# A change to a kernel

A Trainium2 kernel in raw Bass. Each change is traced through the code before it is run; then its result is given, and at the end why.

## The inputs

From the reference program:

~~~python
D_MODEL = 1024
BATCH = 1
SEQ = 1024
DEPTH = 1
HEAD_DIM = D_MODEL // 16
ATTN_HEADS = 6
ATTN_WIDTH = ATTN_HEADS * HEAD_DIM
ATTN_PATTERNS = ((128, 1), (512, 4), (2048, 16))
HEADS_PER_PATTERN = ATTN_HEADS // len(ATTN_PATTERNS)
CONV_GROUPS = 4
CONV_WIDTH = CONV_GROUPS * HEAD_DIM
CONV_TAPS = 31
LRU_HEADS = 6
LRU_WIDTH = LRU_HEADS * HEAD_DIM
LRU_CONV_TAPS = 4
LRU_C = 8.0
MIX_WIDTH = ATTN_WIDTH + CONV_WIDTH + LRU_WIDTH
D_FF = 4 * D_MODEL
RMS_EPS = 1e-6
LN_EPS = 1e-5
Q0 = 0
K0 = Q0 + ATTN_WIDTH
V0 = K0 + ATTN_WIDTH
CA0 = V0 + ATTN_WIDTH
CG0 = CA0 + CONV_WIDTH
LG0 = CG0 + CONV_WIDTH
LX0 = LG0 + LRU_WIDTH
IN_COLS = LX0 + LRU_WIDTH
DEPTH_2 = 2
N_META = 16
POOL_WIDTH = D_MODEL // 2
POOL_WINDOWS = (2, 4, 8, 16)
POOL_GROUPS = len(POOL_WINDOWS)
POOL_GROUP_DIM = POOL_WIDTH // POOL_GROUPS
N_HEADS = 8
QK_NOPE_DIM = 64
QK_ROPE_DIM = 32
QK_HEAD_DIM = QK_NOPE_DIM + QK_ROPE_DIM
V_HEAD_DIM = 64
MLA_WIDTH = N_HEADS * V_HEAD_DIM
KV_LORA_RANK = 256
def setup_inputs(seed=0):
    out = dict(first_inputs(seed))
    for name, value in second_inputs(seed + 1).items():
        if name != "x":
            out[name + "_2"] = value
    return out
def setup_inputs(seed=0):
    import zlib
    import numpy as np
    out = dict(_drawn_inputs(seed))
    spreads = {}
    factors = {'norm1_g': 5.015,
     'conv_dw_b': 4.877,
     'conv_ln_g': 7.251,
     'conv_ln_b': 8.0,
     'lru_ba': 8.0,
     'lru_bx': 8.0,
     'norm2_g': 3.235,
     'final_g': 2.85,
     'meta_tokens_2': 4.621,
     'norm_gain_2': 8.0,
     'pool_scale_2': 8.0,
     'q_a_norm_gain_2': 8.0,
     'kv_a_norm_gain_2': 8.0,
     'w_q_b_2': 2.707,
     'q_norm_gain_2': 8.0,
     'k_norm_gain_2': 8.0}
    for name, (base, spread) in spreads.items():
        noise = np.random.default_rng([zlib.crc32(name.encode()), seed]).standard_normal(out[name].shape)
        drawn = base * np.exp(spread * noise) if base else spread * noise
        out[name] = __import__('jax').numpy.asarray(drawn.astype(out[name].dtype))
    for name, factor in factors.items():
        out[name] = (out[name] * factor).astype(out[name].dtype)
    return out
~~~

## The kernel

This version passes the check below. Parts that the changes do not touch are left out, as marked.

~~~python
from contextlib import ExitStack
import numpy as np
import concourse.bass as bass
from concourse import mybir
F32 = mybir.dt.float32
F32R = mybir.dt.float32r
I32 = mybir.dt.int32
ALU = mybir.AluOpType
ACT = mybir.ActivationFunctionType
AX = mybir.AxisListType.X
P = 128
DM = 1024
KC = DM // P
T1 = 1024
META = 16
T2 = T1 + META
TP = 1044
TB = -(-TP // P)
# ... lines 19 to 21 left out
CUTS1 = (META, META + 512, T2)
CUTS2 = (0, 348, 696, TP)
CUTS_MID = (META, 348, 696, T2)
def own_columns(p, cuts):
    off = META if cuts == CUTS1 else 0
    return cuts[p] - off, cuts[p + 1] - off
EPS = 1e-6
RW = 1060
# ... lines 30 to 35 left out
FG = 4
# ... lines 37 to 54 left out
CONST_COLS = dict(ident=0, ones=128, ones96=256, causal=384, after=512, invcnt=640, meta=704)
NCONST = 720
def shape_constants():
# ... lines 58 to 65 left out
    for g, w in enumerate(POOLW):
# ... lines 67 to 85 left out
    def value(self, back=0):
        n = self.n - back
        return n if self.reg is None else self.reg * self.per + n
    def wait(self, eng, back=0):
# ... lines 90 to 107 left out
def build(nc, xT, metaT, pos, params, consts, bands, lru_w, wstream, outT):
    with ExitStack() as ctx:
        def sem(name):
            return ctx.enter_context(nc.semaphore(name))
# ... lines 112 to 120 left out
        X_, _ = place("residual", KC * TP)
# ... lines 122 to 126 left out
        C_, _ = place("shape_consts", NCONST)
        V_, _ = place("params", NPARAM)
        S_, _ = place("small", 64)
        R_, r_at = place("work", NR * RW)
        U_, _ = place("head_out", 384)
        F_, _ = place("ff_split", 8 * RW, F32R, offset=r_at)
        G_, _ = place("pool_split", 8 * RW, F32R, offset=r_at + 4 * 8 * RW)
        assert at[0] <= nc.sbuf_usable_end, (at[0], nc.sbuf_usable_end)
        X, Ah, Al = chunks(X_, KC, TP), chunks(Ah_, KC, TP), chunks(Al_, KC, TP)
        Wraw, Wh, Wl = chunks(Wraw_, 2, UW), chunks(Wh_, 2, UW), chunks(Wl_, 2, UW)
        R, F, G = chunks(R_, NR, RW), chunks(F_, 8, RW), chunks(G_, 8, RW)
        ident, ones = C_[:, 0:128], C_[:, 128:256]
        ones96 = C_[:, 256:384]
# ... lines 140 to 145 left out
        def values(h):
            o = 8 * RW + TB * P * (h % 2)
            return R_[:, o:o + TB * P].rearrange("p (t c) -> p t c", c=P)
        ring0 = 2 * TB * P
        def prob(k):
            o = 8 * RW + ring0 + QP * (k % PRING)
# ... lines 152 to 158 stand in the diff
        qb = tuple(X_[:, 4 * TP + QP * i:4 * TP + QP * i + QP] for i in range(2))
        qsq = tuple(X_[:, 4 * TP + QP * i:4 * TP + QP * i + QP] for i in (2, 3))
        rsk = (X_[:, 4 * TP + 4 * QP:4 * TP + 5 * QP], U_[:, 0:QP])
        kb = tuple(X_[:, 7 * TP + QP * i:7 * TP + QP * i + QP] for i in range(2))
# ... lines 163 to 179 left out
        ROUGH = [(i, p) for i in range(TB) for p in range(-(-min(P * (i + 1), TP) // 512))]
# ... lines 181 to 202 left out
        def rough_bank(i, p):
            return (ROUGH_USES.index((i, p))) % 2
# ... lines 205 to 208 left out
        acc = ctx.enter_context(nc.psum_tensor("acc", [P, 2, 3, 512], F32))
        aux = ctx.enter_context(nc.psum_tensor("aux", [P, 2, 512], F32))
        acc_q, acc_n = acc[:, 0, 0, :], acc[:, 0, 2, :]
        acc_s, acc_r = (acc[:, 1, 0, :], acc[:, 1, 1, :]), (acc[:, 0, 1, :], acc[:, 1, 2, :])
        spill_x = nc.dram_tensor("spill_x", (P, KC * TP), F32, kind="Internal").ap()
# ... lines 214 to 216 left out
        sems = {}
        for name in tuple(f"x_in{j}" for j in range(KC)) + tuple(f"reload{j}" for j in range(KC)) + (
# ... lines 219 to 228 left out
            "spilled", "m_spilled", "g_spilled", "g_spilled_late", "stored", "pos_in", "t_spilled", "t_in",
# ... lines 230 to 232 left out
            "rough_ready", "rough_max", "max_ready", "max_turned", "max_row",
            "s_ready", "p_in",
            "piece_done", "piece_free", "piece_squared", "piece_total", "piece_summed", "piece_scale",
            "piece_y", "piece_hi", "piece_lo",
            "gain_squared", "gain_root", "meta_squared", "meta_summed", "meta_scale", "weighed", "plain",
            "weighed_free", "plain_free", "x1_squared", "x1_total", "x1_summed", "x1_scale", "x1_done",
# ... lines 239 to 244 left out
        SPILL_ORDER = (2, 4, 5, 6, 7, 0, 1, 3)
        SPILLED = (16 * KC, 16 * KC + 16)
        NORM_ORDER = {
            2: (("add", 0), ("norm", 0, 0, 4), ("add", 1), ("norm", 0, 4, 6), ("norm", 0, 6, 8), ("norm", 1, 0, 8)),
            3: (("add", 0), ("norm", 0, 0, 3), ("add", 1), ("norm", 0, 3, 5), ("norm", 0, 5, 8), ("add", 2),
# ... lines 250 to 263 left out
        def _(sp):
            c = counts()
            sp.dma_start(C_[:], consts).then_inc(sems["consts_in"], 16)
# ... lines 267 to 281 left out
        def _(pool):
# ... lines 283 to 296 left out
            def split_loop(first, end):
                with pool.Fori(first // 2, end // 2) as i:
                    for s in range(2):
                        pool.wait_ge(w_in[s], i * 16 + 16)
                        pool.wait_ge(sems["unit_done"], i * 2 + (s - 1))
                        nc.gpsimd.tensor_tensor(S_[:, 62:63], C_[:, 128:129], C_[:, 128:129], ALU.add)
# ... lines 303 to 324 left out
        def _(pe):
# ... lines 326 to 334 left out
            def take_aux(s):
                aux_free[s].wait(pe)
                aux_free[s].step()
# ... lines 338 to 347 left out
            def matrix(s, ws, w0, ks, m, hi, lo, pieces, arrive=None, last=None):
                take(s)
                end = len(ks) - 1
                if arrive is None:
                    for j, k in enumerate(ks):
                        chunk_products(s, ws, w0, j, k, m, hi, lo, pieces, j == 0, False, (0, 1))
                    await_low()
                    for j, k in enumerate(ks):
                        ins = chunk_products(s, ws, w0, j, k, m, hi, lo, pieces, False, j == end, (2,))
                else:
                    await_low()
                    for j, k in enumerate(ks):
# ... lines 360 to 415 left out
            def sum_piece(p, cuts):
                a, b = own_columns(p, cuts)
                c["piece_total"].step()
                pe.wait_ge(sems["piece_total"], c["piece_total"].value())
                if p >= 2:
                    pe.wait_ge(sems["piece_scale"], c["piece_total"].value() - 2)
                nc.tensor.matmul(aux[:, p % 2, 0:b - a], ones, R[:, 8, a:b], start=True,
                                 stop=True).then_inc(sems["piece_summed"], 1)
# ... lines 424 to 430 left out
            def close_two(ws, pieces, cuts):
                n, w = pieces
                for p in range(n):
                    for s in range(2):
# ... lines 435 to 443 left out
                        else:
                            for k in range(KC):
# ... lines 446 to 448 left out
                                if s == 0 and k == 4:
                                    sum_piece(p - 1, cuts)
            def close_down(ws, cuts):
                n = len(cuts) - 1
# ... lines 453 to 455 left out
                for p in range(n):
                    a, b = cuts[p] - META, cuts[p + 1] - META
                    for s in range(2):
                        if p == 0:
                            take(s)
                        for k in range(FG):
                            for t, (wt, x) in enumerate(pairs):
# ... lines 463 to 470 left out
                            if p and s == 1 and k == 1:
                                sum_piece(p - 1, cuts)
            def open_two(ws, pieces, cuts):
# ... lines 474 to 487 left out
                begin(0, 0)
                for k in range(ahead):
                    arrived(0, k)
                    piece_products(0, ws[0], 0, w, k, k == 0, False, (0, 1))
# ... lines 492 to 498 stand in the diff
                    if k + ahead < KC:
# ... lines 500 to 505 stand in the diff
                for p in range(1, n):
                    for k in range(KC):
                        for s in range(2):
                            if k == 0:
# ... lines 510 to 515 left out
            def norm_sum(s, pieces, squares):
# ... lines 517 to 520 left out
                for p in range(n):
                    ins = nc.tensor.matmul(acc[:, s, p, 0:w], ones, squares[:, p * w:p * w + w],
# ... lines 523 to 534 left out
            for j in range(3):
                c["to_pe"].step()
                pe.wait_ge(sems["to_pe"], c["to_pe"].value())
                for s, col in ((0, 384), (1, 0)):
                    take(s)
                    for p in range(2):
                        ins = nc.tensor.matmul(acc[:, s, p, :], R[:, 17, col + 128 * j:col + 128 * j + 128],
# ... lines 542 to 547 left out
            for rnd in range(2):
# ... lines 549 to 551 left out
                for j in range(2):
                    src = X[:, 2 + j, :] if rnd == 0 else R[:, 2 + j, :]
                    for p in range(2):
                        ins = nc.tensor.matmul(acc[:, rnd, p, :], ones, src[:, p * 512:p * 512 + 512],
# ... lines 556 to 559 left out
            def scores(g, j, b):
# ... lines 561 to 563 left out
                for i in range(4):
                    t = 4 * b + i
                    bank = acc[:, b, i // 2, 256 * (i % 2):256 * (i % 2) + 256]
                    has = (t > 0) if g == 0 else (t % 2 == 1)
                    if g < 2:
                        kt = t - 1 if has else t
                        nc.tensor.matmul(bank[:, 0:128], q[rows, 128 * t:128 * t + 128],
                                         k[rows, 128 * kt:128 * kt + 128], start=True, stop=True)
                    ins = nc.tensor.matmul(bank[:, 128:256], q[rows, 128 * t:128 * t + 128],
                                           k[rows, 128 * t:128 * t + 128], start=True, stop=True)
                ins.then_inc(ready[b], 1)
            for g in range(3):
                for half in range(2):
                    take_aux(half)
                    for i in range(4):
                        t = 4 * half + i
                        ins = nc.tensor.transpose(aux[:, half, 128 * i:128 * i + 128],
                                                  R[:, 10 + 3 * g, 128 * t:128 * t + 128], ident)
                    ins.then_inc(aux_ready[half], 1)
                for j in range(2):
                    for b in range(2):
                        scores(g, j, b)
                    for b in range(2):
# ... lines 587 to 589 left out
                        for part in parts:
                            take_aux(part)
                            for i in range(4):
                                ins = nc.tensor.transpose(
                                    aux[:, part, 128 * i:128 * i + 128],
                                    X[:, 1 + b, 256 * i + 128 * part:256 * i + 128 * part + 128], ident)
# ... lines 596 to 613 left out
                        take_aux(0)
                        nc.tensor.matmul(aux[64 * j:64 * j + 64, 0, :], ones[:, 0:64], DG[:, 0:512],
# ... lines 616 to 619 left out
            close_two((1, 0), PIECES1, CUTS1)
            open_two((1, 0), PIECES1, CUTS1)
            def expand_group(first=False, last=False):
                for j in range(2 if first else 0, FG):
                    wide(j % 2, (j + 1) % 2, PIECES1)
                if last:
                    pe.wait_ge(sems["meta_squared"], 1)
                    take_aux(1)
                    for t in range(KC):
                        ins = nc.tensor.matmul(aux[:, 1, 0:META], ones, R[:, 17, META * t:META * t + META],
# ... lines 630 to 650 left out
            ws0 = N_UNITS1 % 2
            for l in range(LAYERS):
                u = [ws0]
                def ws():
# ... lines 655 to 670 stand in the diff
                    c["f_ready"].step()
                    pe.wait_ge(sems["f_ready"], c["f_ready"].value())
                    matrix(j % 2, w, j * 128, [j], P, G, G[:, 4:8, :], PIECES2, None,
                           None if j < 3 else sems["unit_done"])
# ... lines 675 to 715 left out
                def query_part(g, pc, part):
# ... lines 717 to 720 left out
                    for j in (2 * part, 2 * part + 1):
                        if g == 0 and pc == 0:
                            pe.wait_ge(sems["a_ready"], a_count + j + 3)
                        for t, (wt, x) in enumerate(((Wh, Ah), (Wh, Al), (Wl, Ah))):
# ... lines 725 to 745 left out
                def turn_values(g, pc):
# ... lines 747 to 749 left out
                    for i in range(3):
                        c0 = min(P * (3 * pc + i), LASTQ)
                        ins = nc.tensor.transpose(acc_n[:, 64 * i:64 * i + 64], R[64:128, 16, c0:c0 + P],
                                                  ident[64:128, 64:128])
                    ins.then_inc(sems["v_turned"], 1)
                    n_free[0] = (sems["v_in"], k)
                def rough_scores(h, i, p):
                    qh, kh = F[:, 4 * (h % 2) + Q0, :], F[:, 4 * (h % 2) + K0, :]
                    n = min(512, min(P * (i + 1), TP) - 512 * p)
                    bank = rough_bank(i, p)
                    if r_free[bank] is not None:
                        pe.wait_ge(*r_free[bank])
# ... lines 762 to 765 left out
                    ins = nc.tensor.matmul(acc_r[bank][:, 0:n], qh[:, min(P * i, LASTQ):min(P * i, LASTQ) + P],
                                           kh[:, 512 * p:512 * p + n], start=True, stop=not diag)
                    if diag:
                        o = P * i - 512 * p
                        ins = nc.tensor.matmul(acc_r[bank][:, o:n], ident_r, causal_r[:, P - n + o:P],
                                               start=False, stop=True)
                    ins.then_inc(sems["rough_ready"], 1)
                    r_free[bank] = (sems["rough_max"], rough_no(l, h, i, p))
                def turn_maxima(h, pc):
                    bank = turn_bank(pc)
                    if r_free[bank] is not None:
                        pe.wait_ge(*r_free[bank])
                    if pc:
                        pe.wait_ge(sems["max_ready"], 2 * (l * MH + h) + pc)
                    else:
                        pe.wait_ge(sems["rough_max"], rough_no(l, h, 2, 0))
# ... lines 782 to 788 stand in the diff
                def scores(h, n):
                    f0 = 4 * (h % 2)
                    q2 = (F[:, f0 + Q0, :], F[:, f0 + Q0 + 1, :])
                    k2 = (F[:, f0 + K0, :], F[:, f0 + K0 + 1, :])
# ... lines 793 to 801 left out
                    for j, lo, w in tiles:
# ... lines 803 to 806 left out
                        for m, (kt, qt) in enumerate(((0, 0), (0, 1), (1, 0))):
                            ins = nc.tensor.matmul(out, k2[kt][:, c0:c0 + P], q2[qt][:, lo:lo + w],
                                                   start=m == 0, stop=(m == 2 and not diag))
                        if diag:
                            n_ = min(P, w)
                            ins = nc.tensor.matmul(out[:, 0:n_], ident_r, after_r[:, P - n_:P],
                                                   start=False, stop=True)
                    ins.then_inc(sems["s_ready"], 1)
                def weigh_values(h, n):
# ... lines 816 to 824 left out
                    for t, lo, w in tiles:
                        end = n in ENDS and t == tiles[-1][0]
                        ins = nc.tensor.matmul(aux[:, b % 2, lo - QP * pc:lo - QP * pc + w], values(h)[:, t, :],
# ... lines 828 to 884 left out
                for bank in range(2):
                    pe.wait_ge(*r_free[bank])
# ... lines 887 to 907 left out
        def _(act):
# ... lines 909 to 914 left out
            def do(ins, name="act_step"):
                ins.then_inc(sems[name], 1)
                c[name].step()
# ... lines 918 to 931 left out
            def square(src, j, slots, part=lambda t: t):
# ... lines 933 to 935 left out
                to = slots[0 if j == 0 else 1 + j % 2]
                do(nc.scalar.activation(part(to), src, ACT.Square), "sq_ready")
# ... lines 938 to 943 left out
            def norm_stats(src, n, width, pieces, s, slots, rs, dim, eps, arrive):
                for j in range(n):
                    arrive(j)
                    square(src(j), j, [t[:, 0:width] for t in slots])
                norm_scale(width, pieces, s, rs, dim, n)
            def norm_pieces(cuts, root=None):
                n = len(cuts) - 1
# ... lines 951 to 959 left out
                for at, step in enumerate(NORM_ORDER[n]):
                    p = step[1]
                    cols, own = slice(cuts[p], cuts[p + 1]), slice(*own_columns(p, cuts))
                    if step[0] == "add":
                        for s in range(2):
# ... lines 965 to 969 left out
                            do(nc.scalar.activation(sq[s][:, own], X[:, KC - 2 + s, cols], ACT.Square,
# ... lines 971 to 977 left out
                    if at in NORM_SCALE_AFTER[n]:
                        p = NORM_SCALE_AFTER[n].index(at)
                        own = slice(*own_columns(p, cuts))
                        c["piece_summed"].step()
                        act.wait_ge(sems["piece_summed"], c["piece_summed"].value())
                        do(nc.scalar.activation(R[:, 10, own], aux[:, p % 2, 0:cuts[p + 1] - cuts[p]], ACT.Ln,
                                                scale=1.0 / DM,
                                                bias=eps_col(EPS, P) if root is None else S_[:, 59:60]))
                        after()
                        do(nc.scalar.activation(R[:, 10, own], R[:, 10, own], ACT.Exp, scale=-0.5), "piece_scale")
            def eps_col(eps, rows):
                col = 60 if eps == 1e-6 else 61
                return S_[0:rows, col:col + 1]
# ... lines 991 to 996 left out
            do(nc.scalar.activation(S_[:, 6:9], V_[:, PARAM_COLS["lam"]:PARAM_COLS["lam"] + 3], ACT.Abs))
            after()
            do(nc.scalar.activation(S_[:, 6:9], S_[:, 6:9], ACT.Exp, scale=-1.0))
            after()
            do(nc.scalar.activation(S_[:, 6:9], S_[:, 6:9], ACT.Ln, bias=1.0), "to_dve")
# ... lines 1002 to 1024 left out
            for n, what in enumerate(z_order):
# ... lines 1026 to 1037 left out
                else:
# ... lines 1039 to 1043 left out
                    else:
                        u = 512 // d
                        to = slot.rearrange("p (r u) -> p u r", r=d)
                        for p in range(2):
                            ins = copy(to[:, u * p:u * p + u, :],
# ... lines 1049 to 1076 left out
            for g in range(3):
                for half in range(2):
# ... lines 1079 to 1082 left out
                    do(copy(X[:, 0, 512 * half:512 * half + 512], aux[:, half, :]), f"aux_free{half}")
                for j in range(2):
# ... lines 1085 to 1087 left out
                    def exps(b):
# ... lines 1089 to 1091 left out
                        for i in range(4):
                            do(nc.scalar.activation(X[:, 1 + b, 256 * i + lo:256 * i + hi],
                                                    X[:, 1 + b, 256 * i + lo:256 * i + hi], ACT.Exp,
                                                    bias=S_[:, 16 + 4 * b + i:17 + 4 * b + i],
                                                    accum_out=S_[:, 24 + 4 * b + i:25 + 4 * b + i]))
                        after()
                        do(nc.scalar.activation(S_[:, 32 + 4 * b:36 + 4 * b], S_[:, 24 + 4 * b:28 + 4 * b],
# ... lines 1099 to 1101 left out
                    for b in range(2):
                        if not (g == 0 and j == 0 and b == 0):
                            act.wait_ge(ready[1 - b].sem, ready[1 - b].value())
                        for part in ((0, 1) if g < 2 else (1,)):
                            aux_ready[part].step()
                            act.wait_ge(aux_ready[part].sem, aux_ready[part].value())
                            do(copy(X[:, 3, 512 * part:512 * part + 512], aux[:, part, :]), f"aux_free{part}")
# ... lines 1109 to 1150 left out
            norm_pieces(CUTS1)
# ... lines 1152 to 1170 left out
            do(nc.scalar.activation(S_[:, 0:8], S_[:, 0:8], ACT.Ln, bias=eps_col(EPS, P)))
            after()
            do(nc.scalar.activation(S_[:, 0:8], S_[:, 0:8], ACT.Exp, scale=0.5), "gain_root")
            do(nc.scalar.activation(R[:, 17, 0:KC * META].rearrange("p (c t) -> p c t", c=KC), X[:, :, 0:META],
                                    ACT.Square), "meta_squared")
            rectify()
            act.wait_ge(sems["meta_summed"], 1)
            do(nc.scalar.activation(R[:, 17, 128:128 + META], aux[:, 1, 0:META], ACT.Ln, scale=1.0 / DM,
# ... lines 1179 to 1182 left out
            def gain_root(j):
                return S_[:, j:j + 1]
            mid = slice(META, T2)
            act.wait_ge(sems["gain_root"], 1)
            for j in range(KC - 2):
# ... lines 1188 to 1196 left out
                do(nc.scalar.activation((R[:, 8, mid], R[:, 9, mid], R[:, 12, mid])[0 if j == 0 else 1 + j % 2],
                                        X[:, j, mid], ACT.Square, scale=gain_root(j)), "weighed")
                if j > 2:
                    act.wait_ge(sems["plain_free"], j - 2)
                do(nc.scalar.activation((R[:, 16, mid], R[:, 13, mid], R[:, 14, mid])[0 if j == 0 else 1 + j % 2],
                                        X[:, j, mid], ACT.Square), "plain")
            def by_signal(j):
                c["to_act"].step()
                act.wait_ge(sems["to_act"], c["to_act"].value())
            for l in range(LAYERS):
                last = l == LAYERS - 1
# ... lines 1208 to 1214 stand in the diff
                        square(X[:, j, :], j, [t[:, 0:TP] for t in SQ])
                    norm_pieces(CUTS2)
                    act.dma_start(spill_x, X_[:]).then_inc(sems["spilled"], 16)
                act.wait_ge(sems["t_spilled"], 16)
                def residual_scale():
                    act.wait_ge(sems["x1_summed"], 1)
                    for p in range(2):
                        do(nc.scalar.activation(R[:, 13, CUTS1[p]:CUTS1[p + 1]], aux[:, p, :], ACT.Ln,
                                                scale=1.0 / DM, bias=eps_col(EPS, P)), f"aux_free{p}")
                    c["aux_free1"].wait(act)
                    do(nc.scalar.activation(R[:, 13, mid], R[:, 13, mid], ACT.Exp, scale=-0.5), "x1_scale")
                for j in range(4):
                    await_unit(j % 2)
                    if j == 0:
                        by_signal(0)
# ... lines 1230 to 1239 stand in the diff
                    do(nc.scalar.activation(cut(R[:, 4 + j, :], PIECES2), acc_view(j % 2, PIECES2),
                                            ACT.Sigmoid), "to_dve")
                    free[j % 2].step()
                for j in range(4):
# ... lines 1244 to 1269 left out
                do(nc.scalar.activation(cut(X[rr, 6, :], PIECES2), acc_view(0, PIECES2, rr), ACT.Square), "to_dve")
# ... lines 1271 to 1290 left out
                def reload(to, src, j):
                    act.dma_start(to, src[:, TP * j:TP * j + TP]).then_inc(sems[f"reload{j}"], 16)
                def key_value_evict(g, pc):
# ... lines 1294 to 1296 left out
                    do(nc.scalar.activation(X[top, 6, c0:c0 + w], acc_n[top, 0:w], ACT.Square), "k_squared")
# ... lines 1298 to 1301 left out
                def query_squares(g, pc):
# ... lines 1303 to 1310 left out
                    do(nc.scalar.activation(qsq[k % 2][:, 0:w], acc_q[:, 0:w], ACT.Square), "q_squared")
# ... lines 1312 to 1340 left out
                def maximum_row(h, pc):
# ... lines 1342 to 1344 left out
                    do(copy(F[32:33, 4 * (h % 2) + Q0, c0:c0 + w], acc_r[turn_bank(pc)][32:33, 0:w]), "max_row")
# ... lines 1346 to 1354 left out
                def inverse_sums(h, pc):
# ... lines 1356 to 1360 left out
                    do(nc.scalar.activation(u, aux[64:128, k % 2, 0:piece_width(pc)], ACT.Ln))
# ... lines 1362 to 1413 left out
                act.wait_ge(sems["spilled"], SPILLED[l])
                for j in range(KC):
                    by_signal(0)
                    reload(X[:, j, :], spill_x, j)
# ... lines 1418 to 1423 left out
        def _(dve):
# ... lines 1425 to 1431 left out
            def do(ins, name="dve_step"):
                ins.then_inc(sems[name], 1)
                c[name].step()
                c[name].wait(dve)
# ... lines 1436 to 1450 left out
            def norm_pieces(cuts, gain, down=False):
                n = len(cuts) - 1
                sq, total = (R[:, 9, :], R[:, 12, :]), R[:, 8, :]
                y = (R[:, 11, :], R[:, 18, :])
                for step in NORM_ORDER[n]:
                    p = step[1]
                    cols, own = slice(cuts[p], cuts[p + 1]), slice(*own_columns(p, cuts))
                    if step[0] == "add":
                        for s in range(2):
# ... lines 1460 to 1467 left out
                            do(vec.tensor_tensor(x, acc[:, s, p, 0:cuts[p + 1] - cuts[p]], x, ALU.add),
                               "piece_free" if p < n - 1 else f"free{s}")
                        for s in range(2):
                            c["piece_squared"].step()
                            dve.wait_ge(sems["piece_squared"], c["piece_squared"].value())
                            do(vec.tensor_tensor(total[:, own], total[:, own], sq[s][:, own], ALU.add),
                               "piece_total" if s else "dve_step")
# ... lines 1475 to 1480 left out
                    if step[2] == 0:
                        c["piece_scale"].step()
                        dve.wait_ge(sems["piece_scale"], c["piece_scale"].value())
# ... lines 1484 to 1527 left out
            def convolve(out, src, taps, w, b, name):
                do(vec.tensor_scalar(out, src[:, 0:T1], V_[:, w:w + 1], b, ALU.mult, ALU.add))
                for k in range(1, taps):
                    do(vec.scalar_tensor_tensor(out, src[:, k:k + T1], V_[:, w + k:w + k + 1], out,
                                                ALU.mult, ALU.add), name if k == taps - 1 else "dve_step")
# ... lines 1533 to 1538 left out
            def conv_taps(t0, t1):
                for t in range(t0, t1):
                    j, k = divmod(t, CONV_TAPS)
                    out, w = X[:, 2 + j, 0:T1], PARAM_COLS["cdw"] + CONV_TAPS * j + k
                    if k == 0:
                        do(vec.tensor_scalar(out, R[:, j, 0:T1], V_[:, w:w + 1], param("cdb", j), ALU.mult, ALU.add))
                    else:
                        do(vec.scalar_tensor_tensor(out, R[:, j, k:k + T1], V_[:, w:w + 1], out,
                                                    ALU.mult, ALU.add))
# ... lines 1548 to 1553 left out
            for j in range(3):
# ... lines 1555 to 1557 left out
                do(vec.tensor_scalar(X[:, 1, full], X[:, 7, full], S_[:, 9 + j:10 + j], None, ALU.mult), "to_act")
# ... lines 1559 to 1566 left out
                do(vec.scalar_tensor_tensor(R[:, 2, full], X[:, 1, full], 1.0, R[:, 2, full], ALU.add, ALU.mult),
# ... lines 1568 to 1572 left out
                do(vec.tensor_tensor_scan(X[:, 1, full], R[:, 18, full], X[:, 0, full], 0.0, ALU.mult, ALU.add))
# ... lines 1574 to 1576 left out
            do(vec.tensor_copy(S_[:, 40:41], S_[:, 60:61]), "to_pe")
# ... lines 1578 to 1585 left out
            for j in range(2):
                do(vec.scalar_tensor_tensor(cut(X[:, 2 + j, :], PIECES1), acc_view(0, PIECES1), -1.0 / 256,
                                            cut(X[:, 2 + j, :], PIECES1), ALU.mult, ALU.add),
# ... lines 1589 to 1596 left out
            for j in range(2):
                y = X[:, 2 + j, full]
                do(vec.scalar_tensor_tensor(y, y, param("clg", j), R[:, 4, full], ALU.mult, ALU.mult))
                do(vec.tensor_scalar(y, y, param("clb", j), None, ALU.add), "to_act")
# ... lines 1601 to 1607 left out
            def take_lse():
# ... lines 1609 to 1614 left out
                src = aux[rows, 0, :]
# ... lines 1616 to 1621 left out
            for g in range(3):
# ... lines 1623 to 1626 left out
                for j in range(2):
                    def stats(b):
# ... lines 1629 to 1634 left out
                        do(vec.scalar_tensor_tensor(pb[:, :, lo:256], sc[:, :, lo:256], HD ** -0.5, band,
                                                    ALU.mult, ALU.add), f"free{b}")
# ... lines 1637 to 1641 left out
                        do(vec.tensor_reduce(S_[:, 16 + 4 * b:20 + 4 * b], pb[:, :, lo:256], AX, ALU.max,
                                             negate=True), "to_act")
                    def finish(b):
                        from_act()
                        pb = X[:, 1 + b, 0:1024].rearrange("p (i k) -> p i k", k=256)[:, :, lo:256]
                        do(vec.reciprocal(S_[:, 44 + 4 * b:48 + 4 * b], S_[:, 24 + 4 * b:28 + 4 * b]))
                        rl = S_[:, 44 + 4 * b:48 + 4 * b].unsqueeze(2).to_broadcast([P, 4, 256 - lo])
                        do(vec.tensor_tensor(pb, pb, rl, ALU.mult), "to_pe")
                        lse = S_[:, 32 + 4 * b:36 + 4 * b]
                        do(vec.tensor_tensor(lse, lse, S_[:, 16 + 4 * b:20 + 4 * b], ALU.subtract))
                        if pend:
                            take_lse()
                        do(vec.tensor_tensor(X[:, 5, 0:512].rearrange("p (i q) -> p i q", q=P),
                                             ident.unsqueeze(1).to_broadcast([P, 4, P]),
# ... lines 1656 to 1676 left out
            do(vec.tensor_tensor(top, R[:, 3, full], R[:, 4, full], ALU.add))
            do(vec.tensor_tensor(top, top, R[:, 5, full], ALU.add), "to_act")
# ... lines 1679 to 1683 left out
            def add_to_residual(j, s, pieces, c0, width):
                x = X[:, j, c0:c0 + width].rearrange("p (a b) -> p a b", a=pieces[0])
                do(vec.tensor_tensor(x, acc_view(s, pieces), x, ALU.add), f"free{s}")
# ... lines 1687 to 1690 left out
            def angles():
                dve.wait_ge(sems["pos_in"], 16)
                do(vec.tensor_scalar(R[:, 14, META:T2], R[:, 13, META:T2].bitcast(I32), float(META), None, ALU.add))
                do(vec.tensor_copy(R[:, 14, 0:META], C_[:, 704:720]))
                do(vec.memset(R[:, 14, T2:TP], 0.0))
                do(vec.tensor_scalar(ang, ang, param("freq"), None, ALU.mult))
            def reduced_angles():
                do(vec.tensor_scalar(k, ang, float(1 / (2 * np.pi)), magic, ALU.mult, ALU.add))
                do(vec.tensor_scalar_add(k, k, -magic))
                do(vec.scalar_tensor_tensor(ang, k, -c1, ang, ALU.mult, ALU.add))
                do(vec.scalar_tensor_tensor(ang, k, -c2, ang, ALU.mult, ALU.add))
                do(vec.scalar_tensor_tensor(ang, k, -c3, ang, ALU.mult, ALU.add))
            def sine_arguments():
# ... lines 1704 to 1706 left out
                do(vec.tensor_tensor(ang, ang, k, ALU.add))
# ... lines 1708 to 1721 left out
            norm_pieces(CUTS1, lambda j: param("norm2", j))
# ... lines 1723 to 1741 left out
            do(vec.tensor_tensor(S_[:, 8:16], V_[:, final:final + 8], V_[:, first:first + 8], ALU.mult))
            do(vec.tensor_tensor(S_[:, 0:8], V_[:, final:final + 8], V_[:, final:final + 8], ALU.mult),
# ... lines 1744 to 1756 left out
            mid = slice(META, T2)
            totals = ((R[:, 8, mid], R[:, 9, mid], R[:, 12, mid], "weighed"),
                      (R[:, 16, mid], R[:, 13, mid], R[:, 14, mid], "plain"))
            for j in range(KC - 2):
                if j % 2:
                    await_unit()
                else:
                    await_ready(0)
                add_to_residual(j, j % 2, PIECES1, META, T1)
                if j > 1:
# ... lines 1767 to 1784 stand in the diff
                        do(vec.scalar_tensor_tensor(X[:, j, mid], X[:, j, mid], param("final", j), R[:, 13, mid],
                                                    ALU.mult, ALU.mult), "x1_done")
                else:
                    norm_pieces(CUTS2, lambda j: param(f"n2_{l}", j))
                    do(vec.memset(R[:, 0:4, 0:16], 0.0), "to_act")
                dve.wait_ge(sems["spilled"], SPILLED[l])
                for g in range(4):
# ... lines 1792 to 1796 left out
                    for k in range(g + 1):
                        first += 2 ** k
                        to = bufs[k % 2]
                        do(vec.tensor_tensor(to[:, first:1060], cur[:, first:1060],
                                             cur[:, first - 2 ** k:1060 - 2 ** k], ALU.add))
                        cur = to
# ... lines 1803 to 1806 left out
                    do(vec.tensor_tensor(y[:, 0:16], cur[:, 16:32], C_[:, 640 + 16 * g:656 + 16 * g], ALU.mult))
# ... lines 1808 to 1848 left out
                do(vec.tensor_tensor(R[rope, 16, 0:TP], X[rope, 4, :], X[rope, 7, :], ALU.add))
# ... lines 1850 to 1882 left out
                do(vec.tensor_copy(S_[:, 40:41], S_[:, 60:61]), "to_act")
                top = slice(64, 128)
                def query_table(g, pc):
# ... lines 1886 to 1895 left out
                    do(vec.tensor_tensor(q[rope, 0:w], q[rope, 0:w], rope_tmp[rope, 0:w], ALU.add))
# ... lines 1897 to 1914 left out
                    do(vec.tensor_copy(hi, key[:, 0:w]), "k_hi")
                    do(vec.tensor_tensor(F[:, 4 * (g % 2) + K0 + 1, c0:c0 + w], key[:, 0:w], hi.bitcast(F32),
                                         ALU.subtract), "k_lo")
                def maximum(h, i, p):
# ... lines 1919 to 1931 stand in the diff
                    w = piece_width(pc)
                    rows = slice(64 * (h % 2), 64 * (h % 2) + 64)
                    y = X[rows, h // 2, QP * pc:QP * pc + w]
                    do(vec.tensor_tensor(y, y, head_inv[k % 2][rows, 0:w], ALU.mult), "inv_used")
                    do(vec.tensor_tensor(y, aux[0:64, k % 2, 0:w], y, ALU.mult), f"av_free{k % 2}")
                dve.wait_ge(sems["g_spilled"], 64 * (l + 1))
                for h in range(2):
                    v1 = values(h)
# ... lines 1940 to 1945 stand in the diff
                    g = h + 1
                    more = g < MH
                    if h == 0:
                        dve.wait_ge(sems["g_spilled_late"], 64 * (l + 1))
# ... lines 1950 to 1995 left out
                do(vec.tensor_copy(S_[:, 40:41], S_[:, 60:61]), "to_act")
                for j in range(2, 4):
                    split(X[:, j, :], Fy[0][:, j, wide], Fy[1][:, j, wide], "f_ready")
                do(vec.tensor_copy(S_[:, 40:41], S_[:, 60:61]), "to_act")
                for j in range(KC):
# ... lines 2001 to 2009 left out
                    do(vec.tensor_tensor(y, y, X[:, j, :], ALU.add), "to_act")
# ... lines 2011 to 2021 left out
def weight_stream(w):
# ... lines 2023 to 2044 left out
    for col in cols:
        unit(w_in[:, :, col:col + P])
# ... lines 2047 to 2050 left out
    for g in range(GROUPS):
        for j in range(FG):
            col = P * (FG * g + j)
            unit(up[:, :, col:col + P])
# ... lines 2055 to 2057 left out
    for l in range(LAYERS):
# ... lines 2059 to 2063 left out
        for j in range(4):
            for s in range(2):
                col = 2592 + P * (2 * j + s)
                unit(wi[:, :, col:col + P])
# ... lines 2068 to 2092 left out
def param_table(w):
# ... lines 2094 to 2096 left out
    def col(v):
        return v.reshape(-1, P).T
    put("norm1", col(w["norm1_g"][0]))
# ... lines 2100 to 2103 left out
    for name, src in (("cdb", "conv_dw_b"), ("clg", "conv_ln_g"), ("clb", "conv_ln_b"), ("lcb", "lru_conv_b"),
                      ("lba", "lru_ba"), ("lbx", "lru_bx"), ("lam", "lru_lambda"), ("norm2", "norm2_g")):
        put(name, col(w[src][0]))
    put("final", col(w["final_g"]))
    for l in range(LAYERS):
        put(f"n2_{l}", col(w["norm_gain_2"][l]))
        put(f"ps_{l}", col(w["pool_scale_2"][l]))
        put(f"qa_{l}", col(w["q_a_norm_gain_2"][l]))
        put(f"kva_{l}", col(w["kv_a_norm_gain_2"][l]))
# ... lines 2113 to 2125 left out
    t[P - (TP - P * (TB - 1)):, PARAM_COLS["rows20"]] = 1.0
    return t
def recurrent_gates(w):
    t = np.zeros((P, 2, 3, P), np.float32)
    for m, name in enumerate(("lru_wa", "lru_wx")):
# ... lines 2131 to 2156 left out
~~~

## The check

Each version is built for the chip and then run in the instruction-level simulator with its race detector on. The run must end, and the outputs must be finite and agree with the reference within bounds. A version can fail by a data race, a semaphore race, a deadlock, NaN or inf, wrong values, a read of memory that it has not written, or a refusal by the build. The simulator fills memory that was never written with NaN and refuses most reads of bytes that still belong to an earlier tile.

## Change 1, to the kernel above

~~~diff
--- before.py
+++ after.py
@@ -152,7 +152,8 @@
             return R_[:, o:o + QP]
         idr0 = ring0 + QP * PRING
         ident_r, causal_r, after_r = (G_[:, idr0 + P * i:idr0 + P * i + P] for i in range(3))
-        extra0 = idr0 + 3 * P
+        row_max = G_[:, idr0 + 3 * P:idr0 + 3 * P + 34 * TB]
+        extra0 = idr0 + 3 * P + 34 * TB
         assert extra0 + QP <= 8 * RW
         rope_tmp = R_[:, 8 * RW + extra0:8 * RW + extra0 + QP]
         head_inv = tuple(R[:, 18, QP * i:QP * i + QP] for i in range(2))
@@ -492,7 +493,6 @@
                 await_low()
                 for k in range(ahead):
                     piece_products(0, ws[0], 0, w, k, False, False, (2,))
-                sum_piece(n - 1, cuts)
                 next_unit()
                 begin(0, 1)
                 for k in range(KC):
@@ -500,6 +500,8 @@
                         arrived(0, k + ahead)
                         piece_products(0, ws[0], 0, w, k + ahead, False, k + ahead == KC - 1)
                     piece_products(1, ws[1], 0, w, k, k == 0, False, (0, 1))
+                    if k == (1 if n == 2 else KC - 1):
+                        sum_piece(n - 1, cuts)
                 await_low()
                 for k in range(KC):
                     piece_products(1, ws[1], 0, w, k, False, k == KC - 1, (2,))
@@ -655,16 +657,16 @@
                     u[0] ^= 1
                     return u[0] ^ 1
                 open_two((ws(), ws()), PIECES2, CUTS_MID if l == 0 else CUTS2)
+                if l == 0:
+                    pe.wait_ge(sems["x1_total"], 1)
+                    pe.wait_ge(sems["piece_scale"], c["piece_total"].value())
+                    for p in range(2):
+                        take_aux(p)
+                        ins = nc.tensor.matmul(aux[:, p, :], ones, R[:, 16, CUTS1[p]:CUTS1[p + 1]],
+                                               start=True, stop=True)
+                    ins.then_inc(sems["x1_summed"], 1)
                 for j in range(2, 8):
                     wide(j % 2, ws(), PIECES2)
-                    if l == 0 and j == 2:
-                        pe.wait_ge(sems["x1_total"], 1)
-                        pe.wait_ge(sems["piece_scale"], c["piece_total"].value())
-                        for p in range(2):
-                            take_aux(p)
-                            ins = nc.tensor.matmul(aux[:, p, :], ones, R[:, 16, CUTS1[p]:CUTS1[p + 1]],
-                                                   start=True, stop=True)
-                        ins.then_inc(sems["x1_summed"], 1)
                 next_unit()
                 w = ws()
                 for j in range(4):
@@ -782,7 +784,7 @@
                     for i in range(3 * pc, 3 * pc + 3):
                         n = min(P, TP - P * i)
                         o = P * (i - 3 * pc)
-                        ins = nc.tensor.matmul(acc_r[bank][32:33, o:o + n], S_[:, 16 + i:17 + i], ident[:, P - n:P],
+                        ins = nc.tensor.matmul(acc_r[bank][0:34, o:o + n], row_max[:, 34 * i:34 * i + 34], ident_r[:, P - n:P],
                                                start=True, stop=True)
                     ins.then_inc(sems["max_turned"], 1)
                     r_free[bank] = (sems["max_row"], wave(l, h, pc))
@@ -1208,7 +1210,7 @@
                 if l == 0:
                     norm_pieces(CUTS_MID, gain_root)
                     for s in range(2):
-                        do(nc.scalar.activation(R[:, 13 + s, mid], X[:, KC - 2 + s, mid], ACT.Square), "x1_squared")
+                        do(nc.scalar.activation(R[:, 14 + s, mid], X[:, KC - 2 + s, mid], ACT.Square), "x1_squared")
                 else:
                     for j in range(KC - 2):
                         updated(j % 2)
@@ -1230,10 +1232,9 @@
                     release(copy(cut(R[:, j, 16:], PIECES2), acc_view(j % 2, PIECES2)), j % 2)
                     if l == 0 and j == 1:
                         residual_scale()
-                if l == 0:
-                    for i, j in enumerate(SPILL_ORDER):
-                        act.wait_ge(sems["x1_done"], i + 1)
-                        act.dma_start(spill_x[:, TP * j:TP * j + TP], X[:, j, :]).then_inc(sems["spilled"], 16)
+                        for i, t in enumerate(SPILL_ORDER):
+                            act.wait_ge(sems["x1_done"], i + 1)
+                            act.dma_start(spill_x[:, TP * t:TP * t + TP], X[:, t, :]).then_inc(sems["spilled"], 16)
                 act.dma_start(R[:, 17, 0:TP], spill_t).then_inc(sems["t_in"], 16)
                 for j in range(4):
                     await_unit(j % 2)
@@ -1767,18 +1768,20 @@
                     for slots in totals:
                         dve.wait_ge(sems[slots[3]], j)
                         do(vec.tensor_tensor(slots[0], slots[0], slots[1 + (j - 1) % 2], ALU.add), slots[3] + "_free")
-            for slots in totals:
+            def last_of(slots):
                 dve.wait_ge(sems[slots[3]], KC - 2)
                 do(vec.tensor_tensor(slots[0], slots[0], slots[1 + (KC - 3) % 2], ALU.add), slots[3] + "_free")
+            last_of(totals[0])
             wide = slice(0, TP)
             for l in range(LAYERS):
                 last = l == LAYERS - 1
                 if l == 0:
                     norm_pieces(CUTS_MID, lambda j: S_[:, 8 + j:9 + j], down=True)
                     do(vec.memset(R[:, 0:4, 0:16], 0.0), "to_act")
+                    last_of(totals[1])
                     for s in range(2):
                         dve.wait_ge(sems["x1_squared"], s + 1)
-                        do(vec.tensor_tensor(R[:, 16, mid], R[:, 16, mid], R[:, 13 + s, mid], ALU.add),
+                        do(vec.tensor_tensor(R[:, 16, mid], R[:, 16, mid], R[:, 14 + s, mid], ALU.add),
                            "x1_total" if s else "dve_step")
                     dve.wait_ge(sems["x1_scale"], 1)
                     for j in SPILL_ORDER:
@@ -1919,13 +1922,14 @@
                     n = min(512, min(P * (i + 1), TP) - 512 * p)
                     col = rough_column(i, p)
                     dve.wait_ge(sems["rough_ready"], rough_no(l, h, i, p))
-                    do(vec.tensor_reduce(S_[:, col:col + 1], acc_r[rough_bank(i, p)][:, 0:n], AX, ALU.max, negate=True), "rough_max")
+                    to = row_max[:, 34 * i + 32:34 * i + 33] if i < 4 else S_[:, col:col + 1]
+                    do(vec.tensor_reduce(to, acc_r[rough_bank(i, p)][:, 0:n], AX, ALU.max, negate=True), "rough_max")
                 def maxima_of(pc):
                     if pc == 1:
-                        do(vec.tensor_tensor(S_[:, 20:22], S_[:, 20:22], S_[:, 25:27], ALU.min), "max_ready")
+                        do(vec.tensor_tensor(row_max[:, 34 * 4 + 32:34 * 5 + 33:34], S_[:, 20:22], S_[:, 25:27], ALU.min), "max_ready")
                     else:
                         do(vec.tensor_tensor(S_[:, 24:25], S_[:, 24:25], S_[:, 30:31], ALU.min))
-                        do(vec.tensor_tensor(S_[:, 22:25], S_[:, 22:25], S_[:, 27:30], ALU.min), "max_ready")
+                        do(vec.tensor_tensor(row_max[:, 34 * 6 + 32:34 * 8 + 33:34], S_[:, 22:25], S_[:, 27:30], ALU.min), "max_ready")
                 def head_out(h, pc):
                     k = wave(l, h, pc)
                     dve.wait_ge(sems["inv_ready"], k)
@@ -1940,6 +1944,7 @@
                     do(vec.tensor_copy(v1[:, 0:8, 64:128], ones[:, 0:64].unsqueeze(1).to_broadcast([P, 8, 64])))
                     do(vec.tensor_scalar(v1[:, 8, 64:128], ones[:, 0:64], param("rows20"), None, ALU.mult))
                 do(vec.tensor_copy(ident_r, ident))
+                do(vec.tensor_scalar(row_max, C_[:, 0:34 * TB], 0.0, None, ALU.mult))
                 do(vec.tensor_copy(causal_r, C_[:, 384:512]))
                 do(vec.tensor_copy(after_r, C_[:, 512:640]))
                 for h in range(-1, MH):
~~~

### Trace

1. Hunks in order.
- `row_max`: F32R, 34·TB = 306 columns of `G_` after the three r-matrices. `extra0` and `rope_tmp` move up by 306.
- `open_two`: `sum_piece(n - 1, cuts)` moves into the slot-1 loop, at k = 1 for n = 2 and k = 7 for n = 3. It touches `aux[:, p % 2]`, `piece_total`, `piece_scale`, `piece_summed`.
- PE: the x1 sum (reads R16, writes both aux banks, `x1_summed`) moves in front of `wide(2)`.
- `turn_maxima`: stationary operand becomes `row_max[:, 34*i:34*i+34]`, moving operand `ident_r`, output rows 0:34.
- ACT: the x1 squares go to `R[:, 14 + s, mid]` instead of `13 + s`.
- ACT: the spill loop moves inside j == 1.
- DVE: `last_of(totals[0])` stays before the layers, while `last_of(totals[1])` moves behind `norm_pieces(CUTS_MID...)`. The x1 total reads `14 + s`.
- DVE: maxima go into `row_max`, which is cleared by a tensor_scalar.

2. `row_max` space. TB = ceil(1044/128) = 9, so 306 columns. `assert extra0 + QP <= 8 * RW` (8480) guards it. ring0 = 2304, and 384 + 306 follow the ring; QP and PRING stand in lines left out, so the total cannot be formed. The buffer lies between `after_r` and `rope_tmp`, disjoint from both by its offsets.

3. Moved `sum_piece`. Can PE now wait in a circle? For n = 2 it runs after `arrived(0, 1 + ahead)`. DVE's order is add 0, norm 0 (0-4), add 1, norm 0 (4-6), and so on; `piece_total` for piece 1 comes from add 1, which needs no sum of piece 1. Whether ACT waits on `piece_summed` before the chunk that PE awaits depends on `NORM_SCALE_AFTER` and `ahead`, both left out. For n = 3 the call comes after chunk 7 of piece 0, and the order shows norm 0 (5-8) before add 2, so the printed part is consistent. Bank 0 for p = 2 is protected by `pe.wait_ge(sems["piece_scale"], total - 2)`: ACT's Ln read of piece 0 precedes its Exp increment. No cycle is visible.

4. PE x1 sum before `wide(2)`. It needs `x1_total`. DVE gets there after its norm, the memset, the last plain addition and ACT's `x1_squared`. None of those needs unit 2. `piece_scale` at the full count plus `take_aux` releases the banks. ACT's `residual_scale` waits for `x1_summed`, which no longer depends on `wide(2)`; slot 0 is freed by ACT's j = 0 copy. This closes.

5. Spill in j == 1. ACT waits `x1_done` i + 1 for eight chunks. DVE raises them after `x1_scale`, which `residual_scale` has just raised. DVE's printed lines between them wait on nothing later from ACT. PE may stall in the wide units meanwhile, then resumes. The renamed index `t` keeps j intact. No deadlock here.

6. Where do the plain squares live? ACT writes `(R[:, 16, mid], R[:, 13, mid], R[:, 14, mid])[0 if j == 0 else 1 + j % 2]`:
- j = 0: R16
- j = 1: R14
- j = 2: R13
- j = 3: R14
- j = 4: R13
- j = 5: R14

DVE in loop trip j = 5 adds `slots[1 + (j - 1) % 2]` = slots[1] = R13, the square of chunk 4. The last one is `slots[1 + (KC - 3) % 2]`: KC = 8, 5 % 2 = 1, slots[2] = R14. So the square of chunk 5 sits in R14 until `last_of(totals[1])` reads it.

7. When does that read happen now? Before the change it ran before DVE's `norm_pieces(CUTS_MID...)`, whose signals ACT needed before finishing its own norm. Now it runs after DVE's whole norm and the memset.

8. When does ACT next write R14? Right after its `norm_pieces(CUTS_MID, gain_root)` comes, with no line between, `do(nc.scalar.activation(R[:, 14 + s, mid], X[:, KC - 2 + s, mid], ACT.Square), "x1_squared")`. For s = 0 the target is R[:, 14, 16:1040], exactly the bytes of chunk 5's plain square. Does any wait hold it? It would need `plain_free` at KC − 2 = 6 or a later DVE signal. The last printed `plain_free` wait is j − 2 = 3 at j = 5. Could an unprinted line in ACT's norm wait for 6? DVE raises the sixth only after its own norm, which waits for ACT's `piece_scale`, raised inside ACT's norm: a wait there before the last scale would deadlock. Waits that the norm itself needs end with DVE's norm signals, all raised before `last_of(totals[1])`. The memset's "to_act" is not consumed between ACT's norm and these squares.

9. Does DVE's own wait help? `dve.wait_ge(sems["x1_squared"], s + 1)` stands after the read in `last_of`, so it orders the following addition after ACT's write but does not order the write after the earlier read. DVE and ACT have separate instruction streams, synchronized only by semaphores, as the Trainium skill's architecture page states. The read and the overwrite of R14 are unordered. If ACT wins, R16 gets the square of chunk 6 in place of chunk 5 and counts it twice. R15 for s = 1 does not collide with the totals.

10. Remaining: `turn_maxima`. K = 128, M = 34, both operands F32R, output partitions 0:34 from start 0, row 32 carrying column 32 of each block. Columns other than 32 are zeroed from `C_[:, 0:306]` (identity, ones, ones96) times 0. Writers: i < 4 by the reduce, 4 and 5 by `34*4+32:34*5+33:34` (2 columns), 6 to 8 by `34*6+32:34*8+33:34` (3 columns). ACT copies only row 32. The clear comes before the head loop on DVE, each step waiting through `do`. The shapes agree.

11. Weighing. The R14 conflict is met in layer 0, ahead of the maxima code, and the missing ordering is there on every schedule, so the race detector should report it. Build space and the `NORM_SCALE_AFTER` timing are possible but unseen risks. The forecast is a data race between DVE's late `last_of(totals[1])` read and ACT's x1 square.

Verdict before the run: it fails with a data race (chance of passing: 6 in 100).

### Result

The version failed with a data race.

~~~text
RaceCondition: Single-core race (core 0)
READ(work_58) without proper synchronization with prior op WRITE(work_58) which is Activation instruction #293, but this READ is only synchronized with Activation instructions through #292.
Prior Instruction I-17082 : ACT Activation out=[dt.float32@work_58_set+14856:[[20140, 128], [1, 1024]]] in=[dt.float32@residual_49_set+6280:[[8352, 128], [1, 1024]], 0, 1, 0] func=ActivationFunctionType.Square  update:S[x1_squared]++1
Current Instruction I-20726 : DVE TensorTensor wait:S[plain]>=6 out=[dt.float32@work_58_set+16976:[[20140, 128], [1, 1024]]] in=[dt.float32@work_58_set+16976:[[20140, 128], [1, 1024]], dt.float32@work_58_set+14856:[[20140, 128], [1, 1024]]] op=AluOpType.add  update:S[plain_free]++1
~~~

## Trying a fix

Steps 6 to 9 found this fault. `work_58` column 14856 is 14 · 1060 + 16, row 14: Activation #293 (I-17082) is the `x1_squared` write for s = 0, and I-20726, waiting only `plain` >= 6, is the late `last_of(totals[1])`. The `plain_free` count needed is 5.

~~~diff
--- before.py
+++ after.py
@@ -1211,5 +1211,6 @@
                     norm_pieces(CUTS_MID, gain_root)
                     for s in range(2):
-                        do(nc.scalar.activation(R[:, 14 + s, mid], X[:, KC - 2 + s, mid], ACT.Square), "x1_squared")
+                        act.wait_ge(sems["plain_free"], KC - 4 + s)
+                        do(nc.scalar.activation(R[:, 13 + s, mid], X[:, KC - 2 + s, mid], ACT.Square), "x1_squared")
                 else:
                     for j in range(KC - 2):
@@ -1782,5 +1783,5 @@
                     for s in range(2):
                         dve.wait_ge(sems["x1_squared"], s + 1)
-                        do(vec.tensor_tensor(R[:, 16, mid], R[:, 16, mid], R[:, 14 + s, mid], ALU.add),
+                        do(vec.tensor_tensor(R[:, 16, mid], R[:, 16, mid], R[:, 13 + s, mid], ALU.add),
                            "x1_total" if s else "dve_step")
                     dve.wait_ge(sems["x1_scale"], 1)
~~~

The loop gives four `plain_free` increments and `last_of` the fifth. The square in row 13 waits for four, the one in row 14 for five, so both follow the last reads. DVE reaches the fifth without needing `x1_squared`, so no circle forms. Row 15, whose earlier use is unseen, is no longer touched. The remaining risks are the moved `sum_piece`, the spill inside j == 1, and the `row_max` clear against spills and left-out readers, all hidden so far. Chance of passing: 69 in 100.

The patched version passed the check.

The pass confirms that the row 13 and 14 squares with their waits satisfy the check, though no chip ran the patched version. It cures the fault: the row 14 write now follows the deferred read. It gives up the change's shift to rows 14 and 15, and ACT's second square can no longer start before that addition. The wait for four is likely already covered by the norm's signals. Neither the rows nor the waits were tested alone.

## Why change 1 failed

A wait on a signal covers the other engine's work only up to the increment it counts. In the message the reader's `plain >= 6`, and all of DVE's earlier waits with it, stop one Activation short of the overwrite, and no wait of ACT holds the overwrite until after the read. In the passing kernel both last additions preceded DVE's norm, whose signals ACT's norm consumes. A chip is exposed too (not run): the Trainium skill's architecture page says engines run independently and synchronize only through semaphores, so R16 could take chunk 6 twice and lose chunk 5.

The trace in hindsight. Steps 6 to 9 decided it. One count in step 8 is false: "`plain_free` at KC − 2 = 6" and "DVE raises the sixth". The adds run under `if j > 1`, so j = 2, 3, 4, 5 give four increments and `last_of(totals[1])` gives the fifth; there is no sixth. The finding stands with 5. Step 8 also argued about unprinted norm lines, and step 3 left `NORM_SCALE_AFTER` and `ahead` open, as step 2 left the space total. The patched version keeps the moved `sum_piece`, the early x1 sum, the spill in j == 1 and the 34-column `row_max` product, so those doubts are settled for the check.

To carry over. When a change delays the last read of a rotating scratch row past a phase whose signals used to cover it, list the other engine's next write to that row, and require that the write be ordered after that read, for instance by a wait on the increment of that read or of a later compute instruction of the reading engine, directly or through another engine, or that it go to a row that is free.
